# A change to a kernel

A Trainium2 kernel in raw Bass. Each change is traced through the code before it is run; then its result is given, and at the end why.

## The inputs

From the reference program:

~~~python
D_MODEL = 2048
BATCH = 1
SEQ = 512
DEPTH = 2
DEC_BATCH = 8
DEC_SEQ = 4
PAST_LEN = 2048
PAGE_SIZE = 128
N_A_LAYERS = DEPTH // 2
N_B_LAYERS = DEPTH - N_A_LAYERS
CONV_WIDTH = 3
CONV_DIM = D_MODEL
N_HEADS = 8
HEAD_DIM = D_MODEL // (2 * N_HEADS)
V_DIM = 2 * HEAD_DIM
QK_DIM = N_HEADS * 2 * HEAD_DIM
ATTN_DIM = N_HEADS * V_DIM
ROT_DIM = HEAD_DIM // 4
ROPE_THETA = 500000.0
Q_BLOCK = 128
EPS = 1e-6
LAMBDA_INITS = tuple(0.8 - 0.6 * math.exp(-0.3 * (N_A_LAYERS + j)) for j in range(N_B_LAYERS))
kernel_name = 'yoco_shortconv_diffattn_step'
_drawn_inputs = setup_inputs
def setup_inputs(seed: int = 0) -> dict:
    key = jax.random.key(seed)
    ks = jax.random.split(key, 20)
    f32 = jnp.float32
    n_pages = PAST_LEN // PAGE_SIZE
    n_used = DEC_BATCH * n_pages
    n_phys = n_used + max(1, n_used // 4)
    def nrm(k, shape, scale):
        return jax.random.normal(k, shape, f32) * scale
    def gain(k, shape):
        return 1.0 + 0.02 * jax.random.normal(k, shape, f32)
    page_table = jax.random.permutation(ks[0], n_phys)[:n_used].reshape(DEC_BATCH, n_pages).astype(jnp.int32)
    return {
        'x_prompt': nrm(ks[1], (BATCH, SEQ, D_MODEL), 1.0),
        'x_sample': nrm(ks[2], (DEC_BATCH, DEC_SEQ, D_MODEL), 1.0),
        'state_conv': nrm(ks[3], (N_A_LAYERS, DEC_BATCH, CONV_WIDTH - 1, CONV_DIM), 1.0),
        'cache_k': nrm(ks[4], (n_phys, PAGE_SIZE, N_HEADS, 2, HEAD_DIM), 1.0),
        'cache_v': nrm(ks[5], (n_phys, PAGE_SIZE, N_HEADS, V_DIM), 1.0),
        'page_table': page_table,
        'norm_a': gain(ks[6], (N_A_LAYERS, D_MODEL)),
        'w_in_a': nrm(ks[7], (N_A_LAYERS, D_MODEL, 4 * CONV_DIM), D_MODEL ** -0.5),
        'conv_w': nrm(ks[8], (N_A_LAYERS, CONV_WIDTH, CONV_DIM), CONV_WIDTH ** -0.5),
        'w_out_a': nrm(ks[9], (N_A_LAYERS, CONV_DIM, D_MODEL), CONV_DIM ** -0.5),
        'norm_kv': gain(ks[10], (D_MODEL,)),
        'w_kv': nrm(ks[11], (D_MODEL, QK_DIM + ATTN_DIM), D_MODEL ** -0.5),
        'k_norm': gain(ks[12], (HEAD_DIM,)),
        'norm_b': gain(ks[13], (N_B_LAYERS, D_MODEL)),
        'w_in_b': nrm(ks[14], (N_B_LAYERS, D_MODEL, QK_DIM + ATTN_DIM), D_MODEL ** -0.5),
        'q_norm': gain(ks[15], (N_B_LAYERS, HEAD_DIM)),
        'lam': nrm(ks[16], (N_B_LAYERS, 4, HEAD_DIM), 0.1),
        'subln_w': gain(ks[17], (N_B_LAYERS, V_DIM)),
        'w_out_b': nrm(ks[18], (N_B_LAYERS, ATTN_DIM, D_MODEL), ATTN_DIM ** -0.5),
    }
def setup_inputs(seed=0):
    import zlib
    import numpy as np
    out = dict(_drawn_inputs(seed))
    spreads = {}
    factors = {'norm_kv': 2.833, 'k_norm': 3.044, 'norm_b': 5.992, 'q_norm': 8.0, 'subln_w': 8.0}
    for name, (base, spread) in spreads.items():
        noise = np.random.default_rng([zlib.crc32(name.encode()), seed]).standard_normal(out[name].shape)
        drawn = base * np.exp(spread * noise) if base else spread * noise
        out[name] = __import__('jax').numpy.asarray(drawn.astype(out[name].dtype))
    for name, factor in factors.items():
        out[name] = (out[name] * factor).astype(out[name].dtype)
    return out
~~~

## The kernel

This version passes the check below. Parts that the changes do not touch are left out, as marked.

~~~python
import math
from contextlib import ExitStack
import concourse.bass as bass
from concourse import mybir
F32 = mybir.dt.float32
F32R = mybir.dt.float32r
I32 = mybir.dt.int32
ALU = mybir.AluOpType
ACT = mybir.ActivationFunctionType
AX = mybir.AxisListType
ds = bass.ds
P = 128
D = 2048
KT = D // P
SEQ = 512
NSEQ, NEW = 8, 4
CONV = 3
H = 8
HC = 2 * H
HD = 128
VD = 256
PAGE = 128
NPG = 16
PAST = NPG * PAGE
G = 2
GP = SEQ // G
GS = NSEQ * NEW // G
GT = GP + GS
T = G * GT
TT = SEQ // P
ROT = HD // 4
# ... lines 32 to 41 left out
class Chain:
    def __init__(self, eng, sem, base=0):
        self.eng, self.sem, self.base, self.n = eng, sem, base, 0
    def link(self, ins):
        ins.then_inc(self.sem, 1)
        self.n += 1
        self.eng.wait_ge(self.sem, self.base + self.n)
# ... lines 49 to 69 left out
def rsqrt(act, step, at, total, n, m, out, out_squared=None):
    act.activation(out, total, ACT.Ln, bias=m.EPSC[0:total.shape[0], 0:1], scale=1.0 / n).then_inc(step, 1)
    act.wait_ge(step, at + 1)
    if out_squared is not None:
        act.activation(out_squared, out, ACT.Exp, scale=-1.0).then_inc(step, 1)
    return act.activation(out, out, ACT.Exp, scale=-0.5).then_inc(step, 1)
# ... lines 76 to 84 left out
    m.ONES = sb("ones", [P, P])
# ... lines 86 to 88 left out
    m.GSUB = sb("subln_gain", [P, 2])
    m.PS = ctx.enter_context(nc.psum_tensor("psum", [P, 8, 512], F32))
    return m
def read_inputs(nc, m, d, st):
    with ExitStack() as ctx:
        def sb(name, shape, dt=F32):
            return ctx.enter_context(nc.sbuf_tensor(name, shape, dt))
        def sem(name):
            return new_sem(nc, m, name)
# ... lines 98 to 158 left out
        def _(dve):
# ... lines 160 to 172 left out
            dve.tensor_copy(st.STATE[:, :], m.PS[:, 5, 0:KT * GS]).then_inc(dve_step, 1)
# ... lines 174 to 177 left out
        def _(pe):
# ... lines 179 to 197 left out
            pe.matmul(m.PS[:, 4, 256:258], m.ONES[:, :], lprod[:, :], start=True, stop=True).then_inc(lam_sum, 1)
# ... lines 199 to 202 left out
def conv_in(nc, m, d, st):
    cols = [D, 2 * D, 3 * D, 0]
    NB = 4 * KT
    with ExitStack() as ctx:
        def sb(name, shape, dt=F32):
            return ctx.enter_context(nc.sbuf_tensor(name, shape, dt))
        def sem(name):
            return new_sem(nc, m, name)
# ... lines 211 to 225 left out
        psum = [m.PS[:, 2 * s:2 * s + 2, :] for s in range(SLOTS)]
# ... lines 227 to 234 left out
        def _(pool):
            with pool.Fori(0, KT) as j:
                for p in range(4):
                    pool.wait_ge(raw_in[p % 2], j * 32 + 16 * (p // 2 + 1))
                    pool.tensor_tensor(tiles(raw[p % 2][:, :]), tiles(raw[p % 2][:, :]),
                                       m.PAR[:, GA:GA + KT].unsqueeze(2).to_broadcast([P, KT, P]),
                                       ALU.mult).then_inc(scaled, 1)
        @block.scalar
        def _(act):
            def split_hi(j, p):
                act.wait_ge(scaled, j * 4 + (p + 1))
                act.wait_ge(block_done, j * 4 + (p + 1))
                act.activation(m.WH[p % 2][:, :], raw[p % 2][:, :], ACT.Copy).then_inc(hi_ready, 1)
            def body(j, last=False):
# ... lines 249 to 254 left out
                act.activation(lastr[:, :], m.PS[0:18, 6, 0:P], ACT.Copy).then_inc(lr_ready, 1)
# ... lines 256 to 263 left out
                act.activation(st.YH[:, ds(j * T, T)], zs[:, :], ACT.Copy).then_inc(yh_ready, 1)
# ... lines 265 to 271 left out
        def _(dve):
# ... lines 273 to 283 left out
            def body(j, last=False):
# ... lines 285 to 287 left out
                dve.tensor_tensor(grouped(cg[:, :]), psum[0][:, :, 0:GT], grouped(st.RS2[:, :]), ALU.mult).then_inc(evacuated, 1)
# ... lines 289 to 294 left out
                for g in range(G):
                    ins = dve.tensor_tensor(us[:, 4 * g:4 * g + 4, 2:6],
# ... lines 297 to 322 left out
                dve.tensor_tensor(grouped(zs[:, :]), psum[0][:, :, 0:GT], grouped(m.RS[:, :]), ALU.mult).then_inc(evacuated, 1)
# ... lines 324 to 333 left out
                dve.tensor_tensor(grouped(zs[:, :]), psum[1][:, :, 0:GT], grouped(cg[:, :]), ALU.mult).then_inc(evacuated, 1)
# ... lines 335 to 356 left out
def conv_out(nc, m, d, st):
    with ExitStack() as ctx:
        def sb(name, shape, dt=F32):
            return ctx.enter_context(nc.sbuf_tensor(name, shape, dt))
        def sem(name):
            return new_sem(nc, m, name)
# ... lines 363 to 374 left out
        psum = [m.PS[:, 2 * s:2 * s + 2, :] for s in range(SLOTS)]
# ... lines 376 to 391 left out
        def _(act):
            def split_hi(j, s):
                act.wait_ge(raw_in[s % 2], j * 8 + 16 * (s // 2 + 1))
                act.wait_ge(block_done, j + (s + 1))
                act.activation(m.WH[s % 2][:, :], raw[s % 2][:, :], ACT.Copy).then_inc(hi_ready, 1)
            def body(j, last=False):
                for s in range(2):
# ... lines 399 to 401 left out
                    act.activation(m.XH[:, ds((j + s) * T, T)], x1[s][:, :], ACT.Copy).then_inc(xh_ready, 1)
# ... lines 403 to 464 left out
def project_heads(nc, m, d, st, kind):
# ... lines 466 to 470 left out
    with ExitStack() as ctx:
        def sb(name, shape, dt=F32):
            return ctx.enter_context(nc.sbuf_tensor(f"{kind}_{name}", shape, dt))
        def sem(name):
            return new_sem(nc, m, f"{kind}_{name}")
        raw = [sb(f"raw{s}", [P, D]) for s in range(2)]
        plain = [sb(f"plain{s}", [P, T]) for s in range(2)]
# ... lines 478 to 493 left out
        psum = [m.PS[:, 2 * s:2 * s + 2, :] for s in range(2)]
# ... lines 495 to 506 left out
        def _(pool):
            with pool.Fori(0, N // 2) as pair:
                for s in range(2):
                    pool.wait_ge(raw_in[s], pair * 16 + 16)
                    pool.tensor_tensor(tiles(raw[s][:, :]), tiles(raw[s][:, :]),
                                       m.PAR[:, gain:gain + KT].unsqueeze(2).to_broadcast([P, KT, P]),
                                       ALU.mult).then_inc(scaled, 1)
        @block.scalar
        def _(act):
# ... lines 516 to 519 left out
            def split_hi(n, s):
                act.wait_ge(scaled, n + 1)
                act.wait_ge(block_done, n + 1)
                act.activation(m.WH[s][:, :], raw[s][:, :], ACT.Copy).then_inc(hi_ready, 1)
# ... lines 524 to 528 left out
            def store_rows(n, s, slot_uses):
                if turn:
                    act.wait_ge(turned, n + 3)
                    act.wait_ge(rows_out[s], slot_uses * 32 + 32)
                    act.activation(rows[s][:, :], m.PS[:, 6, :], ACT.Copy).then_inc(rows_ready, 1)
                    act.activation(srows[s][:, :], m.PS[0:GS, 7, 0:G * P], ACT.Copy).then_inc(rows_ready, 1)
                    act.wait_ge(rows_ready, n * 2 + 3)
                    act.dma_start(out_p[:, :, ds(n * P, P)], rows[s][:, :].rearrange("p (t c) -> p t c", t=TT)).then_inc(rows_out[s], 16)
                    act.dma_start(out_s[:, :, ds(n * P, P)], srows[s][:, :].rearrange("p (g c) -> p g c", g=G)).then_inc(rows_out[s], 16)
# ... lines 538 to 542 left out
            def square(n, s):
                if norm:
                    act.wait_ge(evacuated, n + 3)
                    act.activation(sq[:, :], plain[s][:, :], ACT.Square).then_inc(sq_ready, 1)
                if silu:
                    act.wait_ge(evacuated, n + 3)
                    act.activation(r[s][:, :], plain[s][:, :], ACT.Exp, scale=-1.0).then_inc(ln_step, 2)
            def body(n, s):
# ... lines 551 to 554 left out
                if not isinstance(n, int) or n >= 2:
                    store_tile(n - 2, s)
                    half = (pair_of(n, s) - 1)
# ... lines 558 to 585 left out
        def _(dve):
# ... lines 587 to 591 left out
            def finish(n, s, uses):
                chain = Chain(dve, dve_step, n * (3 if silu else per))
                t, t32 = tile[s], tile[s][0:ROT, :]
                dve.wait_ge(ln_step, n * 2 + 2)
                dve.wait_ge(scratch_out[s], uses * 16 + 16)
                if turn:
                    dve.wait_ge(turned, n + 1)
# ... lines 599 to 605 stand in the diff
                chain.link(dve.scalar_tensor_tensor(out=t[:, :], in0=plain[s][:, :], scalar=m.PAR[:, ngain:ngain + 1],
                                                    in1=r[s][:, :], op0=ALU.mult, op1=ALU.mult))
                half = ROT // 2
                dve.sem_inc(granted, 1)
                chain.link(dve.stream_shuffle(swap[:, :], t32, [(i + half) % ROT for i in range(ROT)]))
                chain.link(dve.tensor_tensor(swap[:, :], swap[:, :], sin[:, :], ALU.mult))
                chain.link(dve.tensor_tensor(t32, t32, cos[:, :], ALU.mult))
                chain.link(dve.tensor_tensor(t32, t32, swap[:, :], ALU.add))
# ... lines 614 to 616 left out
            def body(n, s, uses):
# ... lines 618 to 620 left out
                if norm or silu:
                    dve.tensor_tensor(grouped(plain[s][:, :]), psum[s][:, :, 0:GT], grouped(m.RS[:, :]), ALU.mult).then_inc(evacuated, 1)
                    if not isinstance(n, int) or n >= 1:
                        finish(n - 1, 1 - s, uses if s else uses - 1)
                else:
                    dve.wait_ge(turned, n + 1)
                    dve.tensor_tensor(grouped(tile[s][:, :]), psum[s][:, :, 0:GT], grouped(m.RS[:, :]), ALU.mult).then_inc(evacuated, 1)
# ... lines 628 to 682 left out
def attention(nc, m, d, st):
    NV = NPG + 1
# ... lines 685 to 687 left out
    NR = st.NR
    last_in = {t % NR: it for t, it in enumerate(items)}
    HQ = HC * NEW
    WQ = H * NEW
    B = 32
    NB = P // B
    NCH = D // B
    GRP = 2
    NG = NPG // GRP
    WHOLE = [1, 5, 9, 13]
    DVE_LO = [3, 7, 11, 15]
    POOL_LO = [p for p in range(NV) if p not in DVE_LO + WHOLE]
    NPARTS = 3
    PART = {p: n % NPARTS for n, p in enumerate(sorted(DVE_LO + POOL_LO))}
    with ExitStack() as ctx:
        def sb(name, shape, dt=F32):
            return ctx.enter_context(nc.sbuf_tensor(name, shape, dt))
        def sem(name):
            return new_sem(nc, m, name)
        ring = [sb(f"ring{s}", [P, D]) for s in range(NR)]
        kth = [sb(f"keys_turned{f}", [P, GRP * D // 2]) for f in range(2)]
# ... lines 709 to 723 left out
        pages = sb("page_ids", [1, NSEQ * NPG], I32)
        qh, kh, vh = sb("q_head", [P, 2 * SEQ]), sb("k_head", [P, 2 * SEQ]), sb("v_head", [P, TT * VD])
        zh = sb("z_head", [P, 2 * SEQ])
        pp = sb("prompt_probs", [P, 2 * SEQ])
        pmx, pden, pinv = sb("prompt_max", [P, 2]), sb("prompt_denom", [P, 2]), sb("prompt_inv", [P, 2])
        pwt = sb("prompt_weights_t", [P, TT * SEQ])
        o = sb("o_head", [P, 2 * SEQ])
        ro = sb("o_rms", [P, SEQ])
        orow = sb("o_rows", [WQ, D])
        ost = sb("o_sample", [P, HC * G * GS])
        page_in = [sem(f"page_in{s}") for s in range(NR)]
        ids_in, granted = sem("ids_in"), sem("b_granted")
        const_ready, const_step = sem("const2_ready"), sem("const2_step")
        cur_ready, qblk_ready = sem("cur_ready"), sem("qblk_ready")
        kt_ready, half_scored, sct_ready, moved = sem("kt_ready"), sem("half_scored"), sem("sct_ready"), sem("moved")
        moved_last = sem("moved_last")
        new_scored, max_ready, max_turned, diag_ready, max_spread = (sem("new_scored"), sem("max_ready"), sem("max_turned"),
                                                                     sem("diag_ready"), sem("max_spread"))
        shifted, exp_ready, den_ready, den_sum, wt_ready, whi_ready, weights_ready = (
            sem("shifted"), sem("exp_ready"), sem("den_ready"), sem("den_sum"), sem("wt_ready"), sem("whi_ready"),
            sem("weights_ready"))
        v_hi, v_lo_pool, v_lo_dve, v_used = sem("v_hi"), sem("v_lo_pool"), sem("v_lo_dve"), sem("v_used")
        olo_ready, orow_ready, o_turned, out_taken = sem("olo_ready"), sem("orow_ready"), sem("o_turned"), sem("out_taken")
        head_in = [sem(f"head_in{n}") for n in range(4)]
        prompt_scored, prompt_maxed, prompt_exp, prompt_w = (sem("prompt_scored"), sem("prompt_maxed"), sem("prompt_exp"),
# ... lines 749 to 754 stand in the diff
        block = ctx.enter_context(nc.Block())
        KEYS = [0, 1]
        SMALL = 1
        PWT = 0
        OUT = m.PS[:, 2:6, :]
        PSC = 6
        NEWS = 0
        def in_slot(some, t):
            return len([u for u in some if u % NR == t % NR and u <= t])
        def arrived(eng, r, t):
# ... lines 765 to 777 stand in the diff
                arrived(eng, r, t)
        def split_done(eng, r, p):
            if p in WHOLE:
                eng.wait_ge(v_used, r * NV + (NV + p + 1))
            for by, sem_ in ((POOL_LO, v_lo_pool), (DVE_LO, v_lo_dve)):
                if p in by:
                    eng.wait_ge(sem_, r * len(by) + (len(by) + by.index(p) + 1))
        def page_turned(eng, i, p):
            eng.wait_ge(kt_ready, i * (2 * NPG) + (p // GRP * 2 * GRP + GRP + p % GRP + 1))
        def rows_of(p):
            return slice(0, P if p < NPG else NEW)
        def take_lo(eng, r, p, signal):
            eng.wait_ge(v_hi, r * len(PART) + (sorted(PART).index(p) + 1))
            rows = rows_of(p)
            eng.tensor_tensor(v_lo_of[PART[p]][rows, :], ring[(NPG + p) % NR][rows, :], v_hi_of[PART[p]][rows, :].bitcast(F32),
                              ALU.subtract).then_inc(signal, 1)
        def chunks(tile):
            return tile[:, :].rearrange("p (g c j) -> p g c j", g=GRP, c=NCH // 2)
        def move_scores(i, quad, blocks, put):
            for b in blocks:
                for a in range(4):
                    src = sct[quad % 2][a * B:(a + 1) * B, :].rearrange("p (g n s r) -> p n g s r", g=2, n=4, s=GRP)
                    dst = pr[b * B:(b + 1) * B, quad * 4 * HQ:(quad + 1) * 4 * HQ].rearrange(
# ... lines 801 to 805 left out
        def _(sp):
# ... lines 807 to 810 left out
            def load(what, seq, p, s):
                if p < NPG:
                    page = sp.value_load(pages[0:1, ds(seq * NPG + p, 1)], min_val=0, max_val=n_phys - 1)
                    src = (cache_k if what == "k" else cache_v)[ds(page, 1), :, :].rearrange("o p n -> (o p) n")
                    dst = ring[s][:, :]
                else:
                    src = new_v[ds(seq, 1), :, :].rearrange("o t n -> (o t) n")
                    dst = ring[s][0:NEW, :]
                sp.sem_inc(granted, 1)
                sp.dma_start(dst, src).then_inc(page_in[s], 16)
# ... lines 821 to 838 left out
            for t, (_, p) in enumerate(items):
                if t >= NPG:
                    if t - NR >= NPG:
                        split_done(sp, NSEQ - 1, p - NR)
                    else:
                        split_done(sp, NSEQ - 2, last_in[t % NR][1])
                    load("v", NSEQ - 1, p, t % NR)
        @block.gpsimd
        def _(pool):
            def take_cur(i):
# ... lines 849 to 855 stand in the diff
            take_cur(0)
            pool.wait_ge(const_step, 3)
            pool.affine_select(out=mask_new[:, :], in_=mask_new[:, :], compare_op=ALU.is_ge, fill=BIG, base=0,
# ... lines 859 to 883 stand in the diff
                act.activation(wst[:, :].rearrange("p (g w) -> p g w", g=NPG)[:, :, 0:WQ],
                               wt[:, :].rearrange("p (g w) -> p g w", g=NPG), ACT.Copy).then_inc(whi_ready, 1)
            def move(i, quad, blocks=range(NB)):
                act.wait_ge(sct_ready, i * NG + (2 * quad + 2))
                move_scores(i, quad, blocks, lambda out, in_: act.activation(out, in_, ACT.Copy)).then_inc(moved, 1)
# ... lines 889 to 892 left out
            def value_hi(r, p):
# ... lines 894 to 896 left out
                if earlier:
                    act.wait_ge(v_used, r * NV + (NV + earlier[-1] + 1))
                else:
                    act.wait_ge(v_used, r * NV + (same[-1] + 1))
                rows = rows_of(p)
                act.activation(v_hi_of[PART[p]][rows, :], ring[(NPG + p) % NR][rows, :], ACT.Copy).then_inc(v_hi, 1)
            def prompt_exps(r, qb):
                n = (qb + 1) * P
                act.wait_ge(prompt_maxed, r * TT + (qb + 1))
# ... lines 906 to 908 left out
            def prompt_weights(r, qb):
                act.wait_ge(prompt_turned, r * TT + (qb + 1))
                act.activation(pwt[:, :].rearrange("p (b t) -> p b t", b=TT)[:, 0:qb + 1, qb * P:(qb + 1) * P],
                               m.PS[:, PWT, 0:(qb + 1) * P].rearrange("p (b t) -> p b t", t=P), ACT.Copy).then_inc(prompt_wt, 1)
            def with_values(r, nxt):
                def hi(*these):
                    for p in these:
                        value_hi(r, p)
                hi(0, 2, 3)
                if nxt:
                    move(r + 1, 3, (0, 1))
                prompt_exps(r, 0)
                hi(4, 6, 7)
                prompt_weights(r, 0)
                prompt_exps(r, 1)
                hi(8, 10)
                prompt_weights(r, 1)
                prompt_exps(r, 2)
                hi(11, 12)
                if nxt:
                    softmax_exp(r + 1)
                prompt_weights(r, 2)
                prompt_exps(r, 3)
                hi(14, 15)
                prompt_weights(r, 3)
# ... lines 934 to 965 stand in the diff
                dve.wait_ge(half_scored, i * (2 * NG) + (2 * g + 4))
                if g >= 4 and g % 2 == 0:
                    dve.wait_ge(moved, i * 4 + (g // 2 - 1))
                w = 4 * GRP * B
                dve.transpose(sct[(g // 2) % 2][:, (g % 2) * w:(g % 2 + 1) * w], m.PS[:, KEYS[g % 2], 0:w]).then_inc(sct_ready, 1)
            def weights_lo(r):
                dve.tensor_copy(wtf[:, :].rearrange("p (g w) -> p g w", w=WQ),
                                wt[:, :].rearrange("p (g w) -> p g w", w=WQ)[:, WHOLE[0]:NPG:4, :])
                dve.wait_ge(whi_ready, r + 1)
                ws = wst[:, :].rearrange("p (g w) -> p g w", g=NPG)
# ... lines 976 to 982 stand in the diff
                        ins = dve.tensor_copy(
# ... lines 984 to 1000 stand in the diff
            def soft_new(i, chain):
                dve.wait_ge(new_scored, i + 1)
                dve.tensor_tensor(prn[:, :].rearrange("p (m q) -> p m q", q=NEW),
                                  m.PS[0:NEW, NEWS, 0:HQ].rearrange("p (m q) -> p m q", q=NEW),
                                  mask_new[:, :].unsqueeze(1).to_broadcast([NEW, HC, NEW]), ALU.add).then_inc(max_ready, 1)
            def soft_max(i, chain):
                dve.wait_ge(sct_ready, i * NG + NG)
# ... lines 1008 to 1011 left out
            def soft_diag(i, chain):
                dve.wait_ge(max_turned, i + 1)
                chain.link(dve.tensor_reduce(mc[:, :], m.PS[0:HQ, SMALL, P:2 * P + NEW], AX.X, ALU.max))
                dve.tensor_scalar(mdiag[:, :], m.IDENT[0:HQ, 0:HQ], mc[:, 0:1], None, ALU.mult).then_inc(diag_ready, 1)
            def soft_shift(i, chain):
                dve.wait_ge(max_spread, i + 1)
                chain.link(dve.tensor_copy(mb[:, :], m.PS[:, SMALL, 320:320 + HQ]))
                dve.tensor_tensor(pr3, pr3, mb[:, :].unsqueeze(1).to_broadcast([P, NPG, HQ]), ALU.subtract).then_inc(shifted, 1)
# ... lines 1020 to 1041 left out
            def prompt_max(r, qb, chain):
                n = (qb + 1) * P
                dve.wait_ge(prompt_scored, r * TT + (qb + 1))
                for c in range(2):
                    dg = m.PS[:, PSC + c, qb * P:n]
                    ins = dve.tensor_tensor(dg, dg, mask_diag[:, :], ALU.add)
                chain.link(ins)
                chain.link(dve.tensor_reduce(pmx[:, :], m.PS[:, PSC:PSC + 2, 0:n], AX.X, ALU.max))
                dve.tensor_scalar(pmx[:, :], pmx[:, :], -SCALE, None, ALU.mult).then_inc(prompt_maxed, 1)
            def prompt_mix(r, qb, chain):
                n = (qb + 1) * P
                dve.wait_ge(prompt_exp, r * (2 * TT) + (2 * qb + 2))
                chain.link(dve.reciprocal(pinv[:, :], pden[:, :]))
                chain.link(dve.tensor_scalar(pp[:, SEQ:SEQ + n], pp[:, SEQ:SEQ + n], pinv[:, 1:2], m.NLAM[:, 0:1],
# ... lines 1056 to 1063 stand in the diff
                        SOFT[n](r + 1, soft)
                step(0)
                prompt_max(r, 0, prompt)
                step(1)
                take_lo(dve, r, 3, v_lo_dve)
                prompt_mix(r, 0, prompt)
                step(2)
                prompt_max(r, 1, prompt)
                take_lo(dve, r, 7, v_lo_dve)
                prompt_mix(r, 1, prompt)
                step(3)
                prompt_max(r, 2, prompt)
                take_lo(dve, r, 11, v_lo_dve)
                prompt_mix(r, 2, prompt)
                prompt_max(r, 3, prompt)
                step(4)
                prompt_mix(r, 3, prompt)
                step(5)
# ... lines 1082 to 1101 stand in the diff
                        ost[:, :].rearrange("p (m t) -> p m t", t=G * GS)[:, 2 * h:2 * h + 2, ds(r * NEW, NEW)],
                        m.PS[:, 2, :].rearrange("p (m w) -> p m w", w=WQ)[:, 2 * h:2 * h + 2, h * NEW:(h + 1) * NEW])
# ... lines 1104 to 1121 stand in the diff
            z4 = st.ZS[:, :].rearrange("p (h e t) -> p h e t", h=H, e=2)
# ... lines 1123 to 1130 stand in the diff
            def with_keys(i):
                pe.wait_ge(qblk_ready, i + 1)
                for g in range(NG):
                    if g >= 2:
                        pe.wait_ge(sct_ready, i * NG + (g - 1))
                    for half in range(2):
                        pe.wait_ge(kt_ready, i * (2 * NPG) + 2 * GRP * g + GRP * (half + 1))
                        for a in range(4):
                            for n in (2 * half, 2 * half + 1):
                                hc = 4 * n + a
                                for c in range(4):
                                    last = pe.matmul(m.PS[a * B:(a + 1) * B, KEYS[g % 2], n * GRP * B:(n + 1) * GRP * B],
                                                     qblk[:, (hc * 4 + c) * B:(hc * 4 + c + 1) * B],
                                                     chunks(kth[half])[:, :, (hc * 4 + c) % (NCH // 2), :],
                                                     start=(c == 0), stop=(c == 3), skip_group_check=True)
                        last.then_inc(half_scored, 1)
                pe.wait_ge(sct_ready, i * NG + (NG - 1))
                for hc in range(HC):
                    last = pe.matmul(m.PS[0:NEW, NEWS, hc * NEW:(hc + 1) * NEW], kcur[:, hc * NEW:(hc + 1) * NEW],
                                     qcur[:, hc * NEW:(hc + 1) * NEW], start=True, stop=True)
                last.then_inc(new_scored, 1)
            def turn_max(i):
# ... lines 1153 to 1155 left out
                pe.transpose(m.PS[0:HQ, SMALL, 2 * P:2 * P + NEW], prn[:, :], m.IDENT[0:NEW, 0:NEW]).then_inc(max_turned, 1)
            def spread_max(i):
                pe.wait_ge(diag_ready, i + 1)
                pe.matmul(m.PS[:, SMALL, 320:320 + HQ], m.ONES[0:HQ, :], mdiag[:, :], start=True, stop=True).then_inc(max_spread, 1)
            def sum_probs(i):
                pe.wait_ge(den_ready, i + 1)
                pe.matmul(m.PS[:, SMALL, 384:384 + HQ], m.ONES[:, :], den[:, :], start=True, stop=False)
                pe.matmul(m.PS[:, SMALL, 384:384 + HQ], m.ONES[0:NEW, :], prn[:, :], start=False, stop=True).then_inc(den_sum, 1)
            def prompt_scores(r, qb):
                if qb == 0:
                    for n in (0, 1, 3):
                        pe.wait_ge(head_in[n], r * 16 + 16)
                else:
                    pe.wait_ge(prompt_exp, r * (2 * TT) + 2 * qb)
                for c in range(2):
                    last = pe.matmul(m.PS[:, PSC + c, 0:(qb + 1) * P], qh[:, c * SEQ + qb * P:c * SEQ + (qb + 1) * P],
                                     kh[:, c * SEQ:c * SEQ + (qb + 1) * P], start=True, stop=True)
                last.then_inc(prompt_scored, 1)
            def prompt_turn(r, qb, nxt):
                pe.wait_ge(prompt_w, r * TT + (qb + 1))
                if qb == 0 and nxt:
                    pe.wait_ge(max_ready, r * 2 + 3)
                if qb:
                    pe.wait_ge(prompt_wt, r * TT + qb)
# ... lines 1180 to 1182 left out
            def prompt_out(r):
                pe.wait_ge(prompt_wt, r * TT + TT)
                for e in range(2):
                    for kb in range(TT):
                        last = pe.matmul(m.PS[:, PSC + e, kb * P:SEQ], vh[:, kb * VD + e * P:kb * VD + (e + 1) * P],
                                         pwt[:, kb * SEQ + kb * P:(kb + 1) * SEQ], start=(kb == 0), stop=(kb == TT - 1),
                                         skip_group_check=True)
                last.then_inc(o_done, 1)
            def prompt_squares(r):
                pe.wait_ge(osq_ready, r + 1)
                for e in range(2):
                    last = pe.matmul(m.PS[:, SMALL, :], m.ONES[:, :], pp[:, e * SEQ:(e + 1) * SEQ],
                                     start=(e == 0), stop=(e == 1))
                last.then_inc(osq_sum, 1)
            def with_values(r, nxt):
                prompt_scores(r, 0)
                pe.wait_ge(weights_ready, r + 1)
                pe.wait_ge(out_taken, r + 1)
                for p in range(NV):
                    if p in WHOLE:
                        value_arrived(pe, r, p)
                        w = wtf[:, WHOLE.index(p) * WQ:(WHOLE.index(p) + 1) * WQ]
                        for c in range(4):
                            last = pe.matmul(OUT[0:WQ, c, :], w, ring[(NPG + p) % NR][:, c * 512:(c + 1) * 512],
                                             start=False, stop=False, skip_group_check=True)
                    else:
                        split_done(pe, r, p)
                        w = wst[:, p * 2 * WQ:(p + 1) * 2 * WQ] if p < NPG else wstn[:, :]
                        for c in range(4):
                            for part in (v_hi_of, v_lo_of):
                                last = pe.matmul(OUT[0:2 * WQ, c, :], w, part[PART[p]][rows_of(p), c * 512:(c + 1) * 512],
                                                 start=(p == 0 and part is v_hi_of), stop=(p == NPG and part is v_lo_of),
                                                 skip_group_check=True)
                    last.then_inc(v_used, 1)
                    if p == 2 and nxt:
                        turn_max(r + 1)
                    if p in (2, 5, 8):
                        prompt_scores(r, (2, 5, 8).index(p) + 1)
                    if p in (3, 6, 9, 12):
                        prompt_turn(r, (3, 6, 9, 12).index(p), nxt)
                    if p == 4 and nxt:
                        spread_max(r + 1)
                    if p == 10 and nxt:
# ... lines 1226 to 1232 stand in the diff
                for t in range(HC):
                    last = pe.transpose(m.PS[:, 2, t * WQ:(t + 1) * WQ], orow[:, t * P:(t + 1) * P], m.IDENT[0:WQ, 0:WQ])
                last.then_inc(o_turned, 1)
            pe.sem_inc(half_scored, 2)
            pe.sem_inc(o_done, 1)
            pe.sem_inc(v_used, NV)
            with_keys(0)
# ... lines 1240 to 1252 left out
def project_out(nc, m, d, st):
    with ExitStack() as ctx:
        def sb(name, shape, dt=F32):
            return ctx.enter_context(nc.sbuf_tensor(name, shape, dt))
        def sem(name):
            return new_sem(nc, m, name)
# ... lines 1259 to 1273 left out
        psum = [m.PS[:, 2 * s:2 * s + 2, :] for s in range(2)]
# ... lines 1275 to 1277 left out
        def _(sp):
            for s in range(2):
                sp.dma_start(ys[s][:, :], d["y_scratch"][s]).then_inc(y_in[s], 16)
# ... lines 1281 to 1283 left out
            for k in range(2, KT):
                sp.wait_ge(yl_ready, k - 1)
                sp.dma_start(ys[k % 2][:, :], d["y_scratch"][k]).then_inc(y_in[k % 2], 16)
# ... lines 1287 to 1296 left out
        def _(act):
            def split_hi(n, s, use):
                act.wait_ge(raw_in[s], use * 16 + 16)
                act.wait_ge(block_done, n + 1)
                act.activation(m.WH[s][:, :], raw[s][:, :], ACT.Copy).then_inc(hi_ready, 1)
            def store(n):
                act.wait_ge(turned, n + 3)
                act.wait_ge(rows_out, n * 32 + 32)
                act.activation(rows[:, :], m.PS[:, 6, :], ACT.Copy).then_inc(rows_ready, 1)
                act.activation(srows[:, :], m.PS[0:GS, 7, 0:G * P], ACT.Copy).then_inc(rows_ready, 1)
                act.wait_ge(rows_ready, n * 2 + 3)
                act.dma_start(out_p[:, :, ds(n * P, P)], rows[:, :].rearrange("p (t c) -> p t c", t=TT)).then_inc(rows_out, 16)
                act.dma_start(out_s[:, :, ds(n * P, P)], srows[:, :].rearrange("p (g c) -> p g c", g=G)).then_inc(rows_out, 16)
# ... lines 1310 to 1312 left out
            for g in range(G):
                act.activation(yh[:, :].rearrange("p (k g t) -> p k g t", k=KT, g=G)[:, :, g, GP:GT],
                               st.YS[:, :].rearrange("p (k g t) -> p k g t", k=KT, g=G)[:, :, g, :], ACT.Copy).then_inc(ys_ready, 1)
            for k in range(KT):
                act.wait_ge(y_in[k % 2], 16 * (k // 2 + 1))
                act.activation(grouped(yh[:, k * T:(k + 1) * T])[:, :, 0:GP], ys[k % 2][:, :].rearrange("p (g t) -> p g t", g=G),
                               ACT.Copy).then_inc(yh_ready, 1)
# ... lines 1320 to 1391 left out
def build(nc, d):
    with ExitStack() as ctx:
# ... lines 1394 to 1397 left out
        st.QS, st.KS, st.ZS = (ctx.enter_context(nc.sbuf_tensor(f"{name}_sample", [P, HC * G * GS], F32)) for name in "qkz")
        with ExitStack() as x:
# ... lines 1400 to 1402 left out
            with ExitStack() as a:
                st.RS2 = a.enter_context(nc.sbuf_tensor("rs_squared", [P, T], F32))
                st.STATE = a.enter_context(nc.sbuf_tensor("state", [P, KT * GS], F32))
                read_inputs(nc, m, d, st)
                st.YH = a.enter_context(nc.sbuf_tensor("y_hi", [P, KT * T], F32R))
                st.YL = a.enter_context(nc.sbuf_tensor("y_lo", [P, KT * T], F32R))
# ... lines 1409 to 1416 left out
        st.YS = ctx.enter_context(nc.sbuf_tensor("y_sample", [P, HC * G * GS], F32))
        st.NR = 7
# ... lines 1419 to 1459 left out
~~~

## The check

Each version is built for the chip and then run in the instruction-level simulator with its race detector on. The run must end, and the outputs must be finite and agree with the reference within bounds. A version can fail by a data race, a semaphore race, a deadlock, NaN or inf, wrong values, a read of memory that it has not written, or a refusal by the build. The simulator fills memory that was never written with NaN and refuses most reads of bytes that still belong to an earlier tile.

## Change 1, to the kernel above

~~~diff
--- before.py
+++ after.py
@@ -599,7 +599,8 @@
                 if silu:
                     chain.link(dve.tensor_scalar(r[s][:, :], r[s][:, :], 1.0, None, ALU.add))
                     chain.link(dve.reciprocal(r[s][:, :], r[s][:, :]))
-                    chain.link(dve.tensor_tensor(t[:, :], plain[s][:, :], r[s][:, :], ALU.mult))
+                    chain.link(dve.scalar_tensor_tensor(out=t[:, :], in0=plain[s][:, :], scalar=m.GSUB[:, s:s + 1],
+                                                        in1=r[s][:, :], op0=ALU.mult, op1=ALU.mult))
                     dve.tensor_copy(keep[:, ds(n * G * GS, G * GS)].rearrange("p (g t) -> p g t", g=G),
                                     grouped(t[:, :])[:, :, GP:GT]).then_inc(tile_ready, 1)
                     return
@@ -749,6 +750,7 @@
                                                              sem("prompt_w"))
         prompt_turned, prompt_wt, o_done, o_taken = sem("prompt_turned"), sem("prompt_wt"), sem("o_done"), sem("o_taken")
         osq_ready, osq_sum, o_ln, y_ready, y_out = sem("osq_ready"), sem("osq_sum"), sem("o_ln"), sem("y_ready"), sem("y_out")
+        normed, y_stored = sem("normed"), sem("y_stored")
         dve_soft, dve_prompt, dve_tail = sem("b_dve_soft"), sem("b_dve_prompt"), sem("b_dve_tail")
         wait_taken = sem("wait_taken")
         fin_sq, fin_sum, fin_r = sem("fin_sq"), sem("fin_sum"), sem("fin_r")
@@ -765,13 +767,13 @@
             first = in_slot(range(NPG), t + NR * len(items))
             eng.wait_ge(page_in[t % NR], r * (16 * len(range(t % NR, len(items), NR))) + 16 * (first + t // NR + 1))
         def key_arrived(eng, i, p):
-            if isinstance(i, int):
+            if isinstance(i, int) and i == 0:
                 eng.wait_ge(page_in[p % NR], 16 * (p // NR + 1))
             else:
                 arrived(eng, i - 1, p)
         def value_arrived(eng, r, p):
             t = NPG + p
-            if isinstance(r, int):
+            if isinstance(r, int) and r == NSEQ - 1:
                 before = in_slot(range(NPG), t + NR * len(items)) + (NSEQ - 1) * len(range(t % NR, len(items), NR))
                 eng.wait_ge(page_in[t % NR], 16 * (before + in_slot(range(NPG, len(items)), t)))
             else:
@@ -849,7 +851,24 @@
                 for dst, src in ((qcur, st.QS), (kcur, st.KS)):
                     pool.tensor_copy(dst[:, :].rearrange("p (m t) -> p m t", t=NEW),
                                      src[:, :].rearrange("p (m t) -> p m t", t=G * GS)[:, :, ds(i * NEW, NEW)]).then_inc(cur_ready, 1)
+            def lo_parts(r):
+                for p in POOL_LO:
+                    take_lo(pool, r, p, v_lo_pool)
+            def gate(r):
+                pool.wait_ge(head_in[2], r * 16 + 16)
+                pool.wait_ge(o_ln, r * 2 + 2)
+                o3 = o[:, :].rearrange("p (e t) -> p e t", e=2)
+                pool.tensor_tensor(o3, o3, ro[:, :].unsqueeze(1).to_broadcast([P, 2, SEQ]), ALU.mult).then_inc(normed, 1)
+                pool.wait_ge(normed, r + 1)
+                pool.tensor_tensor(o[:, :], o[:, :], zh[:, :], ALU.mult).then_inc(y_ready, 1)
+                pool.wait_ge(y_ready, r + 2)
+                pool.sem_inc(wait_taken, 1)
+                pool.dma_start(d["y_scratch"].rearrange("m p t -> p m t")[:, ds(r * 2, 2), :], o3).then_inc(y_out, 16)
+                pool.wait_ge(y_out, r * 16 + 16)
+                pool.sem_inc(y_stored, 1)
             pool.sem_inc(v_lo_pool, len(POOL_LO))
+            pool.sem_inc(y_ready, 1)
+            pool.sem_inc(y_stored, 1)
             pool.memset(mask_new[:, :], 0.0).then_inc(const_step, 1)
             pool.memset(mask_diag[:, :], 0.0).then_inc(const_step, 1)
             pool.memset(qblk[:, :], 0.0).then_inc(const_step, 1)
@@ -859,25 +878,35 @@
                                pattern=[[1, NEW]], channel_multiplier=-1).then_inc(const_ready, 1)
             pool.affine_select(out=mask_diag[:, :], in_=mask_diag[:, :], compare_op=ALU.is_ge, fill=BIG, base=0,
                                pattern=[[-1, P]], channel_multiplier=1).then_inc(const_ready, 1)
-            with pool.Fori(0, NSEQ - 1) as r:
-                pool.wait_ge(new_scored, r + 1)
-                take_cur(r + 1)
-                for p in POOL_LO:
-                    take_lo(pool, r, p, v_lo_pool)
-            for p in POOL_LO:
-                take_lo(pool, NSEQ - 1, p, v_lo_pool)
+            pool.wait_ge(new_scored, 1)
+            take_cur(1)
+            with pool.Fori(0, NSEQ - 2) as r:
+                lo_parts(r)
+                pool.wait_ge(new_scored, r + 2)
+                take_cur(r + 2)
+                gate(r)
+            for r in range(NSEQ - 2, NSEQ):
+                lo_parts(r)
+                gate(r)
         @block.scalar
         def _(act):
-            def load_head(r):
-                act.wait_ge(o_done, r + 1)
-                for n, (dst, src) in enumerate(((qh, d["q_scratch"]), (kh, d["k_scratch"]), (zh, d["z_scratch"]))):
-                    if n == 2:
-                        act.wait_ge(y_ready, r + 1)
+            def load_head(r, n):
+                if n < 3:
+                    dst, src = ((qh, d["q_scratch"]), (kh, d["k_scratch"]), (zh, d["z_scratch"]))[n]
                     act.dma_start(dst[:, :].rearrange("p (c t) -> p c t", c=2),
                                   src.rearrange("m p t -> p m t")[:, ds(r * 2, 2), :]).then_inc(head_in[n], 16)
-                act.dma_start(vh[:, :].rearrange("p (t e) -> p t e", t=TT),
-                              d["new_v_prompt"].rearrange("o (t p) h e -> p (o t) (h e)", p=P)[:, :, ds(r * VD, VD)]
-                              ).then_inc(head_in[3], 16)
+                else:
+                    act.dma_start(vh[:, :].rearrange("p (t e) -> p t e", t=TT),
+                                  d["new_v_prompt"].rearrange("o (t p) h e -> p (o t) (h e)", p=P)[:, :, ds(r * VD, VD)]
+                                  ).then_inc(head_in[3], 16)
+            def start_run(r):
+                act.wait_ge(o_done, r + 1)
+                for n in (0, 1, 3):
+                    load_head(r, n)
+                weights_hi(r)
+            def load_gate(r):
+                act.wait_ge(y_ready, r + 1)
+                load_head(r, 2)
             def weights_hi(r):
                 act.wait_ge(wt_ready, r + 1)
                 act.activation(wstn[:, 0:WQ], wtn[:, :], ACT.Copy)
@@ -934,32 +963,28 @@
                 hi(16)
                 act.wait_ge(o_taken, r + 1)
                 act.activation(pp[:, :], o[:, :], ACT.Square).then_inc(osq_ready, 1)
+                act.wait_ge(v_used, r * NV + 2 * NV)
+                act.activation(orow[:, :].rearrange("p (c n) -> p c n", c=4), m.PS[WQ:2 * WQ, 2:6, :], ACT.Copy).then_inc(olo_ready, 1)
                 act.wait_ge(osq_sum, r + 1)
                 rsqrt(act, o_ln, r * 2, m.PS[:, SMALL, 0:SEQ], VD, m, ro[:, :])
-                act.wait_ge(v_used, r * NV + 2 * NV)
-                act.activation(orow[:, :].rearrange("p (c n) -> p c n", c=4), m.PS[WQ:2 * WQ, 2:6, :], ACT.Copy).then_inc(olo_ready, 1)
-                act.wait_ge(y_ready, r + 2)
-                act.dma_start(d["y_scratch"].rearrange("m p t -> p m t")[:, ds(r * 2, 2), :],
-                              o[:, :].rearrange("p (e t) -> p e t", e=2)).then_inc(y_out, 16)
-            act.sem_inc(y_out, 16)
             for quad in range(3):
                 move(0, quad)
             move(0, 3, (0, 1))
             softmax_exp(0)
             with act.Fori(0, NSEQ - 1) as r:
-                load_head(r)
-                weights_hi(r)
+                start_run(r)
                 for quad in range(3):
                     move(r + 1, quad)
+                    if quad == 0:
+                        load_gate(r)
                 with_values(r, True)
-            load_head(NSEQ - 1)
-            weights_hi(NSEQ - 1)
+            start_run(NSEQ - 1)
+            load_gate(NSEQ - 1)
             with_values(NSEQ - 1, False)
             act.wait_ge(out_taken, NSEQ + 1)
             act.activation(pr[:, 0:HC * G * GS], ost[:, :], ACT.Square).then_inc(fin_sq, 1)
             act.wait_ge(fin_sum, 1)
             rsqrt(act, fin_r, 0, m.PS[:, 2, 0:H * G * GS], VD, m, ro[:, 0:H * G * GS])
-            act.wait_ge(y_out, NSEQ * 16 + 16)
         @block.vector
         def _(dve):
             def turn_scores(i, g):
@@ -976,7 +1001,7 @@
                 dve.tensor_tensor(wstn[:, WQ:2 * WQ], wtn[:, :], wstn[:, 0:WQ].bitcast(F32), ALU.subtract)
                 dve.tensor_tensor(ws[:, :, WQ:2 * WQ], wt[:, :].rearrange("p (g w) -> p g w", g=NPG),
                                   ws[:, :, 0:WQ].bitcast(F32), ALU.subtract).then_inc(weights_ready, 1)
-            def with_keys(i):
+            def lay_queries(i):
                 dve.wait_ge(cur_ready, i * 2 + 2)
                 for b in range(NB):
                     for c in range(4):
@@ -984,17 +1009,19 @@
                             qblk[b * B:(b + 1) * B, :].rearrange("p (m c b q) -> p m c b q", m=HC, c=4, b=8)[:, :, c, b, :],
                             qcur[c * B:(c + 1) * B, :].rearrange("p (m q) -> p m q", m=HC))
                 ins.then_inc(qblk_ready, 1)
-                for g in range(NG):
-                    for half in range(2):
-                        for p in range(g * GRP, (g + 1) * GRP):
-                            key_arrived(dve, i, p)
-                            dve.wait_ge(half_scored, i * (2 * NG) + (2 * g + half + 1))
-                            n = D // 2
-                            dve.transpose(kth[half][:, (p % GRP) * n:(p % GRP + 1) * n],
-                                          ring[p % NR][:, half * n:(half + 1) * n]).then_inc(kt_ready, 1)
-                    if g >= 1:
-                        turn_scores(i, g - 1)
-                    if g == 1 and not isinstance(i, int):
+            def turn_keys(i, g):
+                n = D // 2
+                for half in range(2):
+                    for p in range(g * GRP, (g + 1) * GRP):
+                        key_arrived(dve, i, p)
+                        dve.wait_ge(half_scored, i * (2 * NG) + (2 * g + half + 1))
+                        dve.transpose(kth[half][:, (p % GRP) * n:(p % GRP + 1) * n],
+                                      ring[p % NR][:, half * n:(half + 1) * n]).then_inc(kt_ready, 1)
+            def with_keys(i):
+                for g in range(1, NG):
+                    turn_keys(i, g)
+                    turn_scores(i, g - 1)
+                    if g == 1 and not (isinstance(i, int) and i == 0):
                         weights_lo(i - 1)
                 turn_scores(i, NG - 1)
             pr3 = pr[:, :].rearrange("p (g c) -> p g c", c=HQ)
@@ -1056,8 +1083,8 @@
                                              ALU.mult, ALU.mult))
                 dve.scalar_tensor_tensor(out=pp[:, 0:n], in0=pp[:, 0:n], scalar=pinv[:, 0:1], in1=pp[:, SEQ:SEQ + n],
                                          op0=ALU.mult, op1=ALU.add).then_inc(prompt_w, 1)
-            PROMPT_LINKS = 4 * TT + 3
-            def with_values(r, nxt):
+            PROMPT_LINKS = 4 * TT
+            def with_values(r, nxt, after):
                 soft, prompt = Chain(dve, dve_soft, r * SOFT_LINKS + SOFT_LINKS), Chain(dve, dve_prompt, r * PROMPT_LINKS)
                 def step(n):
                     if nxt:
@@ -1082,20 +1109,16 @@
                 take_lo(dve, r, 15, v_lo_dve)
                 assert not nxt or soft.n == SOFT_LINKS
                 dve.wait_ge(o_done, r + 2)
-                dve.wait_ge(y_out, r * 16 + 16)
+                dve.wait_ge(y_stored, r + 1)
                 dve.tensor_copy(o[:, :].rearrange("p (e t) -> p e t", e=2), m.PS[:, PSC:PSC + 2, :]).then_inc(o_taken, 1)
-                dve.wait_ge(head_in[2], r * 16 + 16)
-                dve.wait_ge(o_ln, r * 2 + 2)
-                for e in range(2):
-                    oe = o[:, e * SEQ:(e + 1) * SEQ]
-                    prompt.link(dve.scalar_tensor_tensor(out=oe, in0=oe, scalar=m.GSUB[:, e:e + 1], in1=ro[:, :],
-                                                         op0=ALU.mult, op1=ALU.mult))
-                prompt.link(dve.tensor_tensor(o[:, :], o[:, :], zh[:, :], ALU.mult))
                 assert prompt.n == PROMPT_LINKS
-                dve.sem_inc(y_ready, 1)
+                if after:
+                    turn_keys(r + 2, 0)
                 dve.wait_ge(olo_ready, r + 1)
                 dve.tensor_tensor(orow[:, :].rearrange("p (c n) -> p c n", c=4), m.PS[0:WQ, 2:6, :],
                                   orow[:, :].rearrange("p (c n) -> p c n", c=4), ALU.add).then_inc(orow_ready, 1)
+                if after:
+                    lay_queries(r + 2)
                 dve.wait_ge(o_turned, r + 1)
                 for h in range(H):
                     ins = dve.tensor_copy(
@@ -1104,18 +1127,23 @@
                 ins.then_inc(out_taken, 1)
             dve.sem_inc(v_lo_dve, len(DVE_LO))
             dve.sem_inc(out_taken, 1)
-            dve.sem_inc(y_ready, 1)
             dve.wait_ge(const_step, 3)
             dve.wait_ge(const_ready, 2)
+            lay_queries(0)
+            turn_keys(0, 0)
             with_keys(0)
             first_soft = Chain(dve, dve_soft)
             for n in range(len(SOFT)):
                 SOFT[n](0, first_soft)
-            with dve.Fori(0, NSEQ - 1) as r:
+            turn_keys(1, 0)
+            lay_queries(1)
+            with dve.Fori(0, NSEQ - 2) as r:
                 with_keys(r + 1)
-                with_values(r, True)
+                with_values(r, True, True)
+            with_keys(NSEQ - 1)
+            with_values(NSEQ - 2, True, False)
             weights_lo(NSEQ - 1)
-            with_values(NSEQ - 1, False)
+            with_values(NSEQ - 1, False, False)
             tail = Chain(dve, dve_tail)
             dve.wait_ge(fin_r, 2)
             o4 = ost[:, :].rearrange("p (h e t) -> p h e t", h=H, e=2)
@@ -1123,8 +1151,7 @@
             y4 = st.YS[:, :].rearrange("p (h e t) -> p h e t", h=H, e=2)
             r3 = ro[:, 0:H * G * GS].rearrange("p (h t) -> p h t", h=H)
             for e in range(2):
-                tail.link(dve.scalar_tensor_tensor(out=y4[:, :, e, :], in0=o4[:, :, e, :], scalar=m.GSUB[:, e:e + 1],
-                                                   in1=r3, op0=ALU.mult, op1=ALU.mult))
+                tail.link(dve.tensor_tensor(y4[:, :, e, :], o4[:, :, e, :], r3, ALU.mult))
                 tail.link(dve.tensor_tensor(y4[:, :, e, :], y4[:, :, e, :], z4[:, :, e, :], ALU.mult))
         @block.tensor
         def _(pe):
@@ -1226,7 +1253,7 @@
                         sum_probs(r + 1)
                     if p == 13:
                         prompt_out(r)
-                    if p == 15:
+                    if p == 16:
                         prompt_squares(r)
                 pe.wait_ge(orow_ready, r + 1)
                 pe.sem_inc(wait_taken, 1)
~~~

### Trace

1. Hunks in order.
 - `finish`, silu branch: the product gains `scalar=m.GSUB[:, s:s + 1]`.
 - New semaphores `normed` and `y_stored`.
 - `key_arrived` and `value_arrived`: the int branch narrows to i == 0 and r == NSEQ-1.
 - Pool: `lo_parts` and `gate(r)` (touches `o`, `ro`, `zh`, `y_scratch`, `y_ready`, `y_out`, `wait_taken`); the loop is re-peeled.
 - ACT: `load_head` is split, `load_gate` comes after move quad 0, the `orow` copy precedes the `osq_sum` wait, and the store goes.
 - DVE: `lay_queries` and `turn_keys` are split out, `PROMPT_LINKS` is 16, the gating block with its `head_in[2]` and `o_ln` waits goes, the loop is re-peeled, and the tail loses GSUB.
 - PE: `prompt_squares` moves from p == 15 to p == 16.

2. Does GSUB land on the right half? Z tile n is 2h+e, and slot s is n's parity; `finish(n - 1, 1 - s, ...)` keeps that parity, so column s is e. The prompt path drops GSUB in `gate`, and the sample path drops it in the `tail.link(dve.tensor_tensor(y4...` line, while `keep` copies the scaled `t`. The gain appears once on each path. The operand is a [P,1] SBUF scalar, legal on VectorE, and there are still three links. The lines that fill GSUB are left out, but it lives in `m` and is set up before this phase. Closed.

3. Counts of the gate. `y_ready` starts at 1 by `pool.sem_inc(y_ready, 1)`; gate(0) makes it 2 and waits `r + 2` = 2; gate(7) makes it 9. ACT `load_gate(r)` waits r+1: run 0 passes at 1, and run 1 needs gate(0)'s read of `zh`. `y_out` has no start value now, and gate(r) waits 16(r+1): 16, ..., 128. `y_stored` starts at 1; DVE waits r+1 before overwriting `o`, so run 1 waits for gate(0)'s store. All agree.

4. Is `o` settled when Pool touches it? `pool.wait_ge(o_ln, r * 2 + 2)` follows ACT's rsqrt, which follows `osq_sum`, which follows PE's wait on `osq_ready`, which is the completion of ACT's Square of `o` after `o_taken`. Both the DVE write and the ACT read are finished. Between the two Pool products stands a wait on `normed`; the DMA waits on `y_ready`. Operands are all SBUF, legal for GpSimd. Closed.

5. Chain count: each `prompt_max` has two links and each `prompt_mix` two, so 4 x 4 = 16 = `4 * TT`. The removed three were the gating links. Closed.

6. Early keys. `turn_keys(r+2, 0)` half 0 waits `half_scored` at 16(r+2)+1. With the start value 2 and 16 per sequence, the count after sequence r+1 is 16(r+2)+2, so half 1's wait means every score of r+1 from `kth` and `qblk` is done. Thus `kth` and `qblk` are free, and `lay_queries(r+2)` may write. It needs `cur_ready` 2(r+2)+2, from `take_cur(r + 2)`, which Pool issues before gate(r). At r=5 that is take_cur(7); at r=6 `after` is False. The start has take_cur(0), take_cur(1), matching `lay_queries(0)` and `lay_queries(1)`.

7. Can it hang? Keys 0 and 1 of the next run occupy slots 0 and 1, last held by t=28 (p=12, Pool's low part) and t=29 (p=13, `v_used`). Neither waits on the end of DVE's run. PE at p=16 waits `osq_ready`, which needs `o_done` (p == 13), ACT's `hi(16)` and gate(r-1). Gate(r-1) needs only `head_in[2]` and `o_ln` of the run before, both issued earlier. No cycle is found. The SP loop body is partly left out.

8. What did the removed DVE wait on `o_ln` also order? `prompt_squares` writes bank 1 (`SMALL = 1`), and ACT's `Ln` in `rsqrt(act, o_ln, r * 2, m.PS[:, SMALL, 0:SEQ], ...)` reads that bank. The next `with_keys(r+2)` writes `KEYS[1]`, also bank 1, at g=1. Formerly DVE waited for `o_ln` before it produced those `kt_ready` counts.

9. Following the new paths into that g=1 matmul for r=0, sequence 2: PE's own order gives `prompt_squares`, then `orow_ready`, the transposes, then `with_keys`. `g >= 2` gates the `sct_ready` wait, so g=1 waits only for `kt_ready`. DVE's part before that waits on `olo_ready` (ACT's copy now issued before `osq_sum`), `o_turned`, `cur_ready` (before the gate) and page arrivals. The pages in slots 2 and 3 depend on p=14 and p=15. None of these follows ACT's `Ln`. PE may write bank 1 while ACT reads it; the Trainium skill's PSUM page says a TensorE write and a ScalarE access in one bank and quadrant collide and are not arbitrated. PE's driver lines after `with_keys(0)` are left out; the printed ones contain no such wait. In time the `Ln` will usually come first, but nothing printed orders the pair.

10. What does the end do with `ro`? After run 7 ACT waits `out_taken` 9, squares `ost`, waits `fin_sum`, and then `rsqrt(act, fin_r, 0, ..., ro[:, 0:H * G * GS])` writes columns 0 to 255 of `ro`. Gate(7) on Pool reads all of `ro` in its first product, after `o_ln` 16. Which wait holds ACT back? `out_taken` comes from DVE, whose last steps wait on `olo_ready` and `o_turned`. `normed` is waited only by Pool, `y_stored` 9 by no one, and `y_ready` 9 only by Pool. Before, DVE read `ro` ahead of `out_taken`, which closed this. Now it is a second unordered write after read, certain in the dependency graph even if Pool is usually quick.

11. Do other reuses of `ro` hold? ACT's rsqrt of run r+1 follows `o_taken` r+2, which follows `y_stored` r+2 and hence gate(r). Only the final one is open. `orow` is safe: ACT's copy waits for the next run's `v_used`, after PE's transposes. `wait_taken` is now raised by two engines, but no printed line waits on it.

12. Weighing: arithmetic, counts and progress hold, and no printed line points to a build refusal. Two accesses lost their ordering when DVE stopped waiting for `o_ln`: bank 1 between ACT's `Ln` and PE's next scores, met first in run 0, and `ro` between Pool's gate(7) and ACT's final rsqrt. The forecast is a data race, with bank 1 first; the residual chance of passing is a detector that flags only overlap in time, or an unseen wait.

Verdict before the run: it fails with a data race (chance of passing: 17 in 100).

### Result

The version failed with a data race.

~~~text
PsumBankConflict: PSUM bank conflict (core 0): PE WRITE(psum) and the earlier Activation READ(psum) both use PSUM bank 1, partitions 0-31, and nothing orders them: the earlier instruction is Activation instruction #860 and engine PE is only synchronized with Activation instructions through #859.
Prior Instruction I-6910 : ACT Activation wait:S[osq_sum]>=R[Activation_tmp_6636] out=[dt.float32@o_rms_set:[[512, 128], [1, 512]]] in=[dt.float32@psum_set+512:[[4096, 128], [1, 512]], dt.float32@eps_set:[[1, 128], [1, 1]], 0.00390625, 0] func=ActivationFunctionType.Ln  update:S[o_ln]++1
Current Instruction I-8638 :  PE Matmult wait:S[kt_ready]>=R[PE_tmp_8635] out=[dt.float32@psum_set+512:[[4096, 32], [1, 64]]] in=[dt.float32@keys_turned0_set:[[2048, 128], [1024, 2], [1, 32]], dt.float32@q_blocks_set:[[2048, 128], [1, 32]]] start_tensor_calc=True stop_tensor_calc=False tile_size=(128, 32) tile_position=(0, 0) 
~~~

## Trying a fix

Step 9 found it: Activation #860, I-6910, is the `Ln` reading `SMALL`, bank 1; PE's I-8638 is the `KEYS[1]` matmul after `kt_ready`. PE must wait for `o_ln` before later scores. Step 10's `ro` overwrite needs ACT to wait for `normed` as well.

~~~diff
--- before.py
+++ after.py
@@ -984,4 +984,5 @@
             act.wait_ge(out_taken, NSEQ + 1)
             act.activation(pr[:, 0:HC * G * GS], ost[:, :], ACT.Square).then_inc(fin_sq, 1)
+            act.wait_ge(normed, NSEQ)
             act.wait_ge(fin_sum, 1)
             rsqrt(act, fin_r, 0, m.PS[:, 2, 0:H * G * GS], VD, m, ro[:, 0:H * G * GS])
@@ -1256,4 +1257,5 @@
                     if p == 16:
                         prompt_squares(r)
+                pe.wait_ge(o_ln, r * 2 + 2)
                 pe.wait_ge(orow_ready, r + 1)
                 pe.sem_inc(wait_taken, 1)
~~~

PE now passes run r's `Ln` and `Exp` before later scores reach bank 1. ACT needs only `v_used` and `osq_sum` for them, both already signalled by PE, so no cycle arises; the next `Ln` needs a later `osq_sum`, so the count is safe. `normed` reaches 8 in gate(7), which needs nothing from the final ACT steps. The remaining risk is another lost ordering, perhaps in left-out loader lines. Chance of passing: 84 in 100.

The patched version passed the check.

The run confirms the two waits together; the patched version was not run on a chip, and neither wait was tested alone. The fault is cured with more order than needed: `r * 2 + 2` includes the `Exp`, and PE's transposes no longer overlap the `Ln`. By the printed lines a wait for `r * 2 + 1` after them would do; that version was not run. "PE must wait" is too strong for bank 1: with ACT's old order restored, `orow_ready` would already follow the `Ln`.

## Why change 1 failed

The passing kernel ordered the pair twice: DVE waited for `o_ln`, and ACT issued `rsqrt` before the `orow` copy, so `olo_ready` and `orow_ready` followed the `Ln`. The rule is the message's; the Trainium skill's PSUM page agrees that TensorE and ScalarE on one bank and quadrant collide. A chip would be harmed if the two overlapped; whether they would in time was not run.

The trace in hindsight. The forecast was right. Step 9 decided it: it names bank 1, ACT's `Ln`, the g=1 score matmul and the copy "now issued before `osq_sum`". Step 12 is false in "lost their ordering when DVE stopped waiting for `o_ln`" as regards bank 1: with the old ACT order, `olo_ready` would still have followed the `Ln`, so the swap was needed too. It is inexact for `ro` as well: that order was lost because the read itself moved to Pool, and a DVE wait for `o_ln` would not order Pool's read before ACT's last write. Step 7 is false in "needs only": in Pool's queue gate(r-1) also stands behind `lo_parts(r-1)` and, inside the loop, a wait for `new_scored` at r+1. PE raises that count in `with_keys(r)`, before it begins run r's values, so this adds no cycle.

The counts in steps 3, 5, 6 and 10 recount correctly. The result settles step 9's doubt about an unseen PE wait. Steps 2, 7 and 9 leaned on left-out lines and said so.

Step 10's second fault, `ro` between gate(7) and the final rsqrt, was never reported by a run. The printed lines bear it out, and the patched version orders the pair through `normed`.

To carry over. When a wait is moved to another engine or instructions on one engine are swapped, list every PSUM bank and buffer the old wait or old order protected, and find what still orders each next conflicting access.
